# A change to a kernel

A Trainium2 kernel in Tile for eight cores. Each change is traced through the code before it is run; then its result is given, and at the end why.

## The inputs

From the reference program:

~~~python
D_MODEL = 2048
BATCH = 1
SEQ = 512
DEPTH = 1
A_HEAD_DIM = 128
A_WIDTH = D_MODEL // 2
A_HEADS = A_WIDTH // A_HEAD_DIM
A_CHUNK = 64
B_HEAD_DIM = 128
B_WIDTH = D_MODEL // 2
B_HEADS = B_WIDTH // B_HEAD_DIM
Q_BLOCK = 128
D_FF = -(-(8 * D_MODEL) // (3 * 256)) * 256
N_IN = 4 * A_WIDTH + 3 * B_WIDTH + B_HEADS + 2 * D_MODEL
RMS_EPS = 1e-6
kernel_name = "hgrn2_fox_gated_parallel_sandwich_block"
_drawn_inputs = setup_float32
def setup_float32(seed: int = 0) -> dict:
    key = jax.random.key(0)
    ks = jax.random.split(key, 14)
    f32 = jnp.float32
    def dense(k, fan_in, fan_out):
        return jax.random.normal(k, (DEPTH, fan_in, fan_out), f32) * fan_in ** -0.5
    def gain(k, n):
        return 1.0 + 0.02 * jax.random.normal(k, (DEPTH, n), f32)
    return {
        "x": jax.random.normal(ks[0], (BATCH, SEQ, D_MODEL), f32),
        "w_in": dense(ks[1], D_MODEL, N_IN),
        "b_fox_f": 0.1 * jax.random.normal(ks[2], (DEPTH, B_HEADS), f32),
        "hgrn_lb_logits": jax.random.normal(ks[3], (DEPTH + 1, A_WIDTH), f32),
        "hgrn_norm_w": gain(ks[4], A_HEAD_DIM),
        "w_up_a": dense(ks[5], A_WIDTH, D_MODEL),
        "w_up_b": dense(ks[6], B_WIDTH, D_MODEL),
        "w_o": dense(ks[7], D_MODEL, D_MODEL),
        "norm_mix_pre": gain(ks[8], D_MODEL),
        "norm_mix_post": gain(ks[9], D_MODEL),
        "norm_ffn_pre": gain(ks[10], D_MODEL),
        "norm_ffn_post": gain(ks[11], D_MODEL),
        "w_ffn_in": dense(ks[12], D_MODEL, 2 * D_FF),
        "w_ffn_down": dense(ks[13], D_FF, D_MODEL),
    }
def setup_float32(seed=0):
    import zlib
    import numpy as np
    out = dict(_drawn_inputs(seed))
    spreads = {}
    factors = {'b_fox_f': 3.012,
     'hgrn_norm_w': 5.039,
     'norm_mix_post': 3.387,
     'norm_ffn_pre': 3.452,
     'norm_ffn_post': 5.033}
    for name, (base, spread) in spreads.items():
        noise = np.random.default_rng([zlib.crc32(name.encode()), seed]).standard_normal(out[name].shape)
        drawn = base * np.exp(spread * noise) if base else spread * noise
        out[name] = __import__('jax').numpy.asarray(drawn.astype(out[name].dtype))
    for name, factor in factors.items():
        out[name] = (out[name] * factor).astype(out[name].dtype)
    return out
def setup_inputs():
    return {k: jnp.asarray(v).astype(jnp.bfloat16) for k, v in setup_float32(0).items()}
~~~

## The kernel

This version passes the check below.

~~~python
from contextlib import ExitStack
from concourse import mybir
import concourse.bass as bass
from concourse.masks import make_identity
ALL = ("core_a", "core_b", "hbm")
BF = mybir.dt.bfloat16
F32 = mybir.dt.float32
I32 = mybir.dt.int32
ACT = mybir.ActivationFunctionType
ALU = mybir.AluOpType
AX = mybir.AxisListType
S, D, HD, FF = 512, 2048, 128, 5632
EPS = 1e-6
def input_shard_spec():
    return {
        "b_fox_f": (None, ALL),
        "hgrn_lb_logits": (None, ALL),
        "w_up_a": (None, None, ALL),
        "w_up_b": (None, None, ALL),
        "w_o": (None, None, ALL),
        "w_ffn_down": (None, None, ALL),
        "norm_mix_post": (None, ALL),
        "norm_ffn_pre": (None, ALL),
        "norm_ffn_post": (None, ALL),
    }
def kernel(tc, ins, outs):
    nc = tc.nc
    out = outs[0]
    groups = [list(range(8))]
    V, A, G, T = nc.vector, nc.scalar, nc.gpsimd, nc.tensor
    with tc.sbuf_pool(name="sb", bufs=1) as sb, tc.psum_pool(name="ps", bufs=1) as ps:
        def st(shape, dt, name, tag=None, bufs=1):
            return sb.tile(shape, dt, name=name, tag=tag or name, bufs=bufs)
        cur = [sb]
        def et(shape, dt, name, tag=None, bufs=1):
            return cur[0].tile(shape, dt, name=name, tag=tag or name, bufs=bufs)
        NB = {"mm": 3, "hx": 2, "fx": 2, "up": 1}
        def pt(tag, name, dt=F32):
            return ps.tile([128, 512 if dt == F32 else 1024], dt, name=name, tag=tag, bufs=NB[tag])
        vecs = st([19, 128], BF, "vecs")
        nc.scalar.dma_start(out=vecs[0:16], in_=ins["norm_mix_pre"][0].rearrange("(k p) -> k p", p=128))
        nc.scalar.dma_start(out=vecs[16:18], in_=ins["hgrn_lb_logits"][:, :])
        nc.scalar.dma_start(out=vecs[18:19], in_=ins["hgrn_norm_w"][:, :])
        xs = st([128, 4, D], BF, "xs", tag="B")
        xv = ins["x"][0].rearrange("(c p) d -> p c d", p=128)
        w_in = ins["w_in"][0].rearrange("(k p) n -> p k n", p=128)
        w1 = st([128, 16, 900], BF, "w1", tag="W1")
        w2 = st([128, 16, 512], BF, "w2", tag="W2")
        for c in range(2):
            nc.sync.dma_start(out=xs[:, c], in_=xv[:, c])
        pid = nc.sync.partition_id()
        def wslice(dst, col0, width):
            nc.sync.dma_start(out=dst, in_=w_in[:, :, bass.ds(pid * width + col0, width)])
        wslice(w2[:, :, 0:256], 7176, 256)
        for c in range(2, 4):
            nc.sync.dma_start(out=xs[:, c], in_=xv[:, c])
        wslice(w1[:, :, 0:128], 1024, 128)
        wslice(w1[:, :, 128:256], 0, 128)
        wslice(w1[:, :, 256:384], 2048, 128)
        wslice(w1[:, :, 384:512], 6144, 128)
        wslice(w1[:, :, 512:640], 3072, 128)
        bf_b = st([128, 1], BF, "bf_b")
        with nc.allow_non_contiguous_dma(reason="single gate column"):
            wslice(w1[:, :, 640:641], 7168, 1)
            nc.sync.dma_start(out=bf_b[:], in_=ins["b_fox_f"][0].partition_broadcast(128))
        wslice(w1[:, :, 644:772], 4096, 128)
        wslice(w1[:, :, 772:900], 5120, 128)
        wslice(w2[:, :, 256:512], 9224, 256)
        wu = st([128, 2, 8, 256], BF, "wu")
        wo = st([128, 16, 256], BF, "wo")
        nc.sync.dma_start(out=wu[:, 0], in_=ins["w_up_a"][0].rearrange("(r p) c -> p r c", p=128))
        nc.sync.dma_start(out=wu[:, 1], in_=ins["w_up_b"][0].rearrange("(r p) c -> p r c", p=128))
        wpost = st([128, 256], BF, "wpost")
        wpre = st([128, 256], BF, "wpre")
        wfpost = st([128, 256], BF, "wfpost")
        xo = st([128, 4, 256], BF, "xo")
        with nc.allow_non_contiguous_dma(reason="small vectors"):
            nc.sync.dma_start(out=wpost[:], in_=ins["norm_mix_post"][0].partition_broadcast(128))
            nc.sync.dma_start(out=wpre[:], in_=ins["norm_ffn_pre"][0].partition_broadcast(128))
            nc.sync.dma_start(out=wfpost[:], in_=ins["norm_ffn_post"][0].partition_broadcast(128))
        nc.sync.dma_start(out=xo[:], in_=xv[:, :, bass.ds(pid * 256, 256)])
        wfi = ins["w_ffn_in"][0].rearrange("(k p) n -> p k n", p=128)
        wfs = {}
        def gate(dst, src):
            nc.sync.dma_start(out=dst, in_=src)
        def load_wf(i, t):
            wfs[i] = t
            ks = slice(4 * i, 4 * i + 4)
            for lo, n, off in ((0, 704, 0), (768, 640, FF), (704, 64, FF + 640)):
                nc.sync.dma_start(out=t[:, :, lo : lo + n], in_=wfi[:, ks, bass.ds(pid * 704 + off, n)])
        load_wf(0, st([128, 4, 1408], BF, "wf0"))
        ms = ExitStack()
        ms.enter_context(tc.manual_schedule())
        ident = st([128, 128], BF, "ident")
        make_identity(nc, ident[:])
        mhalf = st([128, 4], F32, "mhalf")
        G.memset(mhalf[:], -0.5)
        tri = st([128, 512], BF, "tri")
        negm = st([128, 128], BF, "negm")
        masks = st([128, 6, 32], F32, "masks")
        sD = st([128, 4, 128], BF, "sD")
        tio = st([128, 32], I32, "tio")
        G.iota(tio[:], pattern=[[1, 32]], base=0, channel_multiplier=0)
        pio = st([128, 32], I32, "pio")
        G.iota(pio[:], pattern=[[0, 32]], base=0, channel_multiplier=1)
        G.memset(tri[:], 1.0)
        G.affine_select(out=tri[:], in_=tri[:], pattern=[[1, 512]], compare_op=ALU.is_ge, fill=0.0, base=0, channel_multiplier=-1)
        G.memset(negm[:], 0.0)
        G.affine_select(out=negm[:], in_=negm[:], pattern=[[-1, 128]], compare_op=ALU.is_ge, fill=-1e30, base=0, channel_multiplier=1)
        G.memset(sD[:], 0.0)
        V.tensor_scalar(pio[:], pio[:], 31, None, op0=ALU.bitwise_and)
        xio = st([128, 32], I32, "xio")
        V.tensor_tensor(xio[:], tio[:], pio[:], op=ALU.bitwise_xor)
        gtm = st([128, 32], F32, "gtm")
        V.tensor_tensor(gtm[:], tio[:], pio[:], op=ALU.is_gt)
        for l in range(5):
            tmp = st([128, 32], I32, "mtmp", bufs=2)
            V.tensor_scalar(tmp[:], xio[:], l, None, op0=ALU.arith_shift_right)
            V.scalar_tensor_tensor(masks[:, l], tmp[:], 1.0, gtm[:], op0=ALU.is_equal, op1=ALU.mult)
        V.tensor_scalar(masks[:, 5], xio[:], 0.0, None, op0=ALU.is_equal)
        sspart = st([128, 4, 2], F32, "sspart")
        rx = st([128, 4], F32, "rx")
        xT = st([128, 16, S], BF, "xT", tag="C")
        NA = 1152
        jxs = st([128, 2, D], BF, "jxs", tag="D")
        def norm0(c):
            jA = jxs[:, c % 2]
            A.activation(jA[:, 0:NA], xs[:, c, 0:NA], ACT.Square, accum_out=sspart[:, c, 0:1])
            V.tensor_tensor_reduce(jA[:, NA:D], xs[:, c, NA:D], xs[:, c, NA:D], 1.0, 0.0, ALU.mult, ALU.add, sspart[:, c, 1:2])
            sv = st([128, 1], F32, "sv", tag="sv", bufs=2)
            V.tensor_scalar(sv[:], sspart[:, c, 0:1], sspart[:, c, 1:2], D * EPS, op0=ALU.add, op1=ALU.add)
            G.tensor_tensor(rx[:, c : c + 1], sv[:], mhalf[:, 0:1], op=ALU.pow)
            dg = st([128, 128], BF, "dg", tag="dg", bufs=2)
            G.tensor_scalar(dg[:], ident[:], rx[:, c : c + 1], float(D) ** 0.5, op0=ALU.mult, op1=ALU.mult)
            return dg
        def turn(c, dg):
            for k4 in range(4):
                tp = pt(("mm", "fx", "hx", "up")[k4], "tp")
                for k in range(4):
                    T.matmul(tp[:, k * 128 : k * 128 + 128], xs[:, c, (k4 * 4 + k) * 128 : (k4 * 4 + k + 1) * 128], dg[:], start=True, stop=True)
                tpv = tp[:].rearrange("p (k t) -> p k t", k=4)
                if k4 % 2 == 0 or (k4 == 3 and c % 2 == 1):
                    V.tensor_tensor(xT[:, k4 * 4 : k4 * 4 + 4, c * 128 : c * 128 + 128], tpv, wmp[:, k4 * 4 : k4 * 4 + 4].unsqueeze(2).to_broadcast([128, 4, 128]), op=ALU.mult)
                else:
                    for k in range(4):
                        A.activation(xT[:, k4 * 4 + k, c * 128 : c * 128 + 128], tpv[:, k], ACT.Copy, scale=wmp[:, k4 * 4 + k : k4 * 4 + k + 1])
        dg0 = norm0(0)
        pv = pt("hx", "pv")
        T.matmul(pv[:, 0:19], vecs[:], ident[0:19, 0:19], start=True, stop=True)
        fv = st([128, 19], F32, "fv")
        V.tensor_copy(fv[:], pv[:, 0:19])
        wmp = fv[:, 0:16]
        dg1 = norm0(1)
        turn(0, dg0)
        turn(1, dg1)
        dg2 = norm0(2)
        hnw = st([128, 1], F32, "hnw")
        V.tensor_scalar(hnw[:], fv[:, 18:19], 0.5 * float(HD) ** 0.5, None, op0=ALU.mult)
        lbd = st([128, 1], F32, "lbd")
        V.tensor_tensor(lbd[:], fv[:, 16:17], fv[:, 17:18], op=ALU.subtract)
        lbt = st([128, 1], F32, "lbt")
        A.activation(lbt[:], lbd[:], ACT.Tanh, scale=0.5)
        hop = st([128, 1], F32, "hop")
        V.tensor_scalar(hop[:], lbt[:], 0.25, 0.75, op0=ALU.mult, op1=ALU.add)
        hom = st([128, 1], F32, "hom")
        V.tensor_scalar(hom[:], lbt[:], -0.25, 0.25, op0=ALU.mult, op1=ALU.add)
        nhom = st([128, 1], F32, "nhom")
        V.tensor_scalar(nhom[:], hom[:], -1.0, None, op0=ALU.mult)
        bfx = st([128, 1], F32, "bfx")
        dg3 = norm0(3)
        ssxh = st([128, 4], F32, "ssxh")
        V.tensor_tensor(ssxh[:], sspart[:, :, 0], sspart[:, :, 1], op=ALU.add)
        V.tensor_scalar(ssxh[:], ssxh[:], 0.5, None, op0=ALU.mult)
        gs_t = st([128, 2, 2, S], BF, "gs_t")
        og = st([128, 2, 2, 8, 256], BF, "og", tag="D")
        mg = st([128, 2, 8, 2, 256], BF, "mg", tag="B")
        arG = st([128, 2, 8, 6], F32, "arG")
        mid = ExitStack()
        mb = mid.enter_context(tc.sbuf_pool(name="mid", bufs=1))
        def at(shape, dt, name, tag=None, bufs=1):
            return mb.tile(shape, dt, name=name, tag=tag or name, bufs=bufs)
        h2g = st([128, 2, 8, 2, 256], BF, "h2g", tag="C")
        x2 = at([128, 4, 256], F32, "x2")
        with tc.sbuf_pool(name="early", bufs=1) as eb:
            cur[0] = eb
            def hsl(h):
                return slice(256 * h, 256 * h + 256)
            def proj(dst, w, col, h):
                for k in range(16):
                    T.matmul(dst, w[:, k, col : col + 128], xT[:, k, hsl(h)], start=(k == 0), stop=(k == 15))
                    yield
            def gates(h, ab):
                p = pt("mm", "pg")
                pv2 = p[:].rearrange("p (m t) -> p m t", m=2)
                for m in range(2):
                    yield from proj(pv2[:, m], w2, ab * 256 + m * 128, h)
                t_ = at([128, 2, 256], BF, "gth")
                A.activation(t_[:], pv2, ACT.Tanh, scale=0.5)
                V.tensor_scalar(gs_t[:, :, ab, hsl(h)], t_[:], 0.5, 0.5, op0=ALU.mult, op1=ALU.add)
            fTs, qds, K0s, Q0s, ths = {}, {}, {}, {}, {}
            def proj_f(h):
                p = pt("mm", "pf")
                yield from proj(p[:, 0:256], w1, 0, h)
                th = et([128, 256], F32, "th")
                A.activation(th[:], p[:, 0:256], ACT.Tanh, scale=0.5)
                fT = et([128, 256], F32, "fT", bufs=2)
                V.tensor_scalar(fT[:], th[:], hom[:], hop[:], op0=ALU.mult, op1=ALU.add)
                K0 = et([128, 256], BF, f"K0{h}", tag=f"K{h}", bufs=2)
                V.tensor_scalar(K0[:], th[:], nhom[:], hom[:], op0=ALU.mult, op1=ALU.add)
                fTs[h], K0s[h] = fT, K0
            def proj_q(h):
                p = pt("mm", "pq")
                yield from proj(p[:, 0:256], w1, 128, h)
                qd = et([128, 256], BF, "qd", bufs=2)
                A.copy(qd[:], p[:, 0:256])
                Q0 = et([128, 256], BF, f"Q0{h}", tag=f"Q{h}", bufs=2)
                V.tensor_tensor(Q0[:], p[:, 0:256], fTs[h][:], op=ALU.mult)
                qds[h], Q0s[h] = qd, Q0
            vi = at([128, 4, 128], BF, "vi")
            sg = et([128, 4, 128], BF, "sg")
            zf = at([128, 4], F32, "zf")
            def proj_tok(c):
                p = pt("mm", "ptok")
                for k in range(16):
                    T.matmul(p[:, 0:385], xT[:, k, c * 128 : c * 128 + 128], w1[:, k, 256:641], start=(k == 0), stop=(k == 15))
                    yield
                V.tensor_scalar(zf[:, c : c + 1], p[:, 384:385], bfx[:], None, op0=ALU.add)
                tg = et([128, 128], F32, "tg", bufs=2)
                A.activation(tg[:], p[:, 256:384], ACT.Tanh, scale=0.5)
                V.tensor_copy(vi[:, c], p[:, 0:128])
                A.copy(vb[:, c], p[:, 128:256])
                V.scalar_tensor_tensor(sg[:, c], tg[:], 1.0, p[:, 256:384], op0=ALU.add, op1=ALU.mult)
            def proj_bqk(h):
                p = pt("mm", "pbq")
                yield from proj(p[:, 0:256], w1, 644, h)
                V.tensor_scalar(bq[:, hsl(h)], p[:, 0:256], HD ** -0.5, None, op0=ALU.mult)
                p2 = pt("mm", "pbk")
                yield from proj(p2[:, 0:256], w1, 772, h)
                V.tensor_copy(bk[:, hsl(h)], p2[:, 0:256])
            sB1 = at([128, 2, 128], BF, "sB1")
            sB2 = at([128, 2, 256], BF, "sB2")
            K8 = {}
            def hgrn_levels(h):
                pd = pt("hx", "pd")
                pdv = pd[:, 0:384].rearrange("p (l c t) -> p l c t", l=6, c=2)
                pm5 = pd[:, 384:448].rearrange("p (c t) -> p c t", c=2)
                pm = pt("hx", "pm")
                pm6 = pm[:, 0:128].rearrange("p (c t) -> p c t", c=2)
                pn = pm[:, 128:256]
                def small(l, kl, ql):
                    for c in range(2):
                        for j in range(4):
                            o = c * 128 + j * 32
                            T.matmul(pdv[32 * j : 32 * j + 32, l, c, :], kl[:, o : o + 32], ql[:, o : o + 32], start=True, stop=True)
                K, Q = [K0s[h]], [Q0s[h]]
                tot = fTs[h]
                small(5, K[0], qds[h])
                for l in range(8):
                    if l < 5:
                        small(l, K[l], Q[l])
                    elif l == 5:
                        for c in range(2):
                            for i in range(2):
                                o = c * 128 + 64 * i
                                T.matmul(pm5[64 * i : 64 * i + 32, c, :], K[5][:, o : o + 32], Q[5][:, o + 32 : o + 64], start=True, stop=True)
                    elif l == 6:
                        for c in range(2):
                            o = c * 128
                            T.matmul(pm6[0:64, c, :], K[6][:, o : o + 64], Q[6][:, o + 64 : o + 128], start=True, stop=True)
                    else:
                        T.matmul(pn, K[7][:, 0:128], Q[7][:, 128:256], start=True, stop=True)
                    B = 1 << l
                    n2 = 256 // (2 * B)
                    tv = tot[:].rearrange("p (n two) -> p n two", two=2)
                    def halves(t):
                        return t[:].rearrange("p (n two b) -> p n two b", two=2, b=B)
                    if l < 7 or h == 1:
                        Qn = et([128, 256], BF, f"Q{l + 1}{h}", tag=f"Q{h}", bufs=2)
                        q0, q1 = halves(Q[l]), halves(Qn)
                        V.tensor_tensor(q1[:, :, 1, :], q0[:, :, 1, :], tv[:, :, 0:1].to_broadcast([128, n2, B]), op=ALU.mult)
                        G.tensor_copy(q1[:, :, 0, :], q0[:, :, 0, :])
                        Q.append(Qn)
                    if l < 7 or h == 0:
                        Kn = et([128, 256], BF, f"K{l + 1}{h}", tag=f"K{h}", bufs=2)
                        k0, k1 = halves(K[l]), halves(Kn)
                        V.tensor_tensor(k1[:, :, 0, :], k0[:, :, 0, :], tv[:, :, 1:2].to_broadcast([128, n2, B]), op=ALU.mult)
                        G.tensor_copy(k1[:, :, 1, :], k0[:, :, 1, :])
                        K.append(Kn)
                    if l < 7:
                        tn = et([128, n2], F32, f"tot{l}")
                        V.tensor_tensor(tn[:], tv[:, :, 0], tv[:, :, 1], op=ALU.mult)
                        tot = tn
                    fill(LV if l < 5 else LV + 1)
                c0 = slice(2 * h, 2 * h + 2)
                dm = et([128, 6, 2, 32], BF, "dm")
                V.tensor_tensor(dm[:], pdv, masks[:].unsqueeze(2).to_broadcast([128, 6, 2, 32]), op=ALU.mult)
                dsum = et([128, 2, 32], F32, "dsum")
                V.tensor_reduce(dsum[:], dm[:].rearrange("p l c t -> p c t l"), axis=AX.X, op=ALU.add)
                for i in range(2):
                    V.tensor_copy(sD[64 * i : 64 * i + 32, c0, 64 * i + 32 : 64 * i + 64], pm5[64 * i : 64 * i + 32])
                for j in range(4):
                    G.tensor_copy(sD[32 * j : 32 * j + 32, c0, 32 * j : 32 * j + 32], dsum[32 * j : 32 * j + 32])
                A.copy(sD[0:64, c0, 64:128], pm6[0:64])
                A.copy(sB1[:, h], pn)
                if h == 0:
                    K8[0] = K[8]
                else:
                    pn2 = pt("hx", "pn2")
                    for i in range(2):
                        T.matmul(pn2[:, i * 256 : i * 256 + 256], K8[0][:, i * 128 : i * 128 + 128], Q[8][:], start=True, stop=True)
                    A.copy(sB2[:], pn2[:].rearrange("p (i t) -> p i t", i=2))
            oaTs, obTs = {}, {}
            oaps = {}
            def hgrn_out1(h):
                poa = pt("hx", "poa")
                ssa = et([128, 2], F32, "ssa")
                for c2 in range(2):
                    c = 2 * h + c2
                    terms = [(sD[:, c], vi[:, c])]
                    if h == 1:
                        for j in range(2):
                            terms.append((sB2[:, j, c2 * 128 : c2 * 128 + 128], vi[:, j]))
                    if c2 == 1:
                        terms.append((sB1[:, h], vi[:, c - 1]))
                    for n, (l_, r_) in enumerate(terms):
                        T.matmul(poa[:, c2 * 128 : c2 * 128 + 128], l_, r_, start=(n == 0), stop=(n == len(terms) - 1))
                for c2 in range(2):
                    jk = et([128, 128], BF, "jk", bufs=2)
                    A.activation(jk[:], poa[:, c2 * 128 : c2 * 128 + 128], ACT.Square, accum_out=ssa[:, c2 : c2 + 1])
                V.tensor_scalar(ssa[:], ssa[:], HD * EPS, None, op0=ALU.add)
                ra = et([128, 2], F32, "ra")
                G.tensor_tensor(ra[:], ssa[:], mhalf[:, 0:2], op=ALU.pow)
                oaps[h] = (poa, ra)
            def hgrn_out2(h):
                poa, ra = oaps[h]
                oa = et([128, 2, 128], BF, "oa")
                tpo = pt("hx", "tpo", BF)
                for c2 in range(2):
                    V.scalar_tensor_tensor(oa[:, c2], poa[:, c2 * 128 : c2 * 128 + 128], ra[:, c2 : c2 + 1], sg[:, 2 * h + c2], op0=ALU.mult, op1=ALU.mult)
                    T.transpose(tpo[:, c2 * 128 : c2 * 128 + 128], oa[:, c2], ident[:])
                oaT = et([128, 256], BF, f"oaT{h}")
                V.tensor_scalar(oaT[:], tpo[:, 0:256], hnw[:], None, op0=ALU.mult)
                oaTs[h] = oaT
            vb = at([128, 4, 128], BF, "vb")
            bq = at([128, S], BF, "bq")
            bk = at([128, S], BF, "bk")
            once = {}
            def fox_tiles():
                if not once:
                    once["cum"] = et([128, S], F32, "cum")
                    once["lfb"] = et([128, 2, 4, 128], BF, "lfb")
                return once["cum"], once["lfb"]
            lzs = {}
            def fox_gate1(h):
                c0 = slice(2 * h, 2 * h + 2)
                az = et([128, 2], F32, "az")
                A.activation(az[:], zf[:, c0], ACT.Abs)
                ez = et([128, 2], F32, "ez")
                A.activation(ez[:], az[:], ACT.Exp, scale=-1.0)
                lz = et([128, 2], F32, "lz")
                A.activation(lz[:], ez[:], ACT.Ln, bias=1.0)
                lzs[h] = lz
            def fox_gate2(h):
                c0 = slice(2 * h, 2 * h + 2)
                lz = lzs[h]
                cum, lfb = fox_tiles()
                lf = et([128, 2], F32, "lf")
                V.scalar_tensor_tensor(lf[:], zf[:, c0], 0.0, lz[:], op0=ALU.min, op1=ALU.subtract)
                lfh = et([128, 2], BF, "lfh")
                V.tensor_copy(lfh[:], lf[:])
                lfl = et([128, 2], F32, "lfl")
                V.tensor_tensor(lfl[:], lf[:], lfh[:], op=ALU.subtract)
                V.tensor_copy(lfb[:, 0, c0], lfh[:].unsqueeze(2).to_broadcast([128, 2, 128]))
                V.tensor_copy(lfb[:, 1, c0], lfl[:].unsqueeze(2).to_broadcast([128, 2, 128]))
            def fox_cum(h):
                cum, lfb = fox_tiles()
                pc = pt("fx", "pc")
                nj = 2 * h + 2
                for j in range(nj):
                    lo = max(0, 128 * j - 256 * h)
                    off = max(0, 256 * h - 128 * j)
                    for e in range(2):
                        T.matmul(pc[:, lo:256], lfb[:, e, j], tri[:, off : off + 256 - lo], start=(j == 0 and e == 0), stop=(j == nj - 1 and e == 1))
                V.tensor_copy(cum[:, hsl(h)], pc[:, 0:256])
            def fox_attn(h):
                cum, lfb = fox_tiles()
                pT = et([128, 4, 256], BF, "pT")
                nj = 2 * h + 2
                pes = []
                for c in range(2 * h, 2 * h + 2):
                    w = (c + 1) * 128
                    pS = pt("fx", "pS")
                    T.matmul(pS[:, 0:w], bq[:, c * 128 : c * 128 + 128], bk[:, 0:w], start=True, stop=False)
                    T.matmul(pS[:, c * 128 : w], ident[:], negm[:], start=False, stop=True)
                    sc = et([128, S], F32, "sc", bufs=2)
                    mx = et([128, 1], F32, "mx", bufs=2)
                    V.tensor_tensor_reduce(sc[:, 0:w], pS[:, 0:w], cum[:, 0:w], 1.0, -3.0e38, ALU.subtract, ALU.max, mx[:])
                    nmx = et([128, 1], F32, "nmx", bufs=2)
                    V.tensor_scalar(nmx[:], mx[:], -1.0, None, op0=ALU.mult)
                    pe = et([128, S], BF, "pe", bufs=2)
                    sme = et([128, 1], F32, "sme", bufs=2)
                    A.activation(pe[:, 0:w], sc[:, 0:w], ACT.Exp, bias=nmx[:], accum_out=sme[:])
                    pes.append((pe, sme))
                    fill(5)
                fill(3 + 2 * h)
                for c in range(2 * h, 2 * h + 2):
                    w = (c + 1) * 128
                    pe, sme = pes[c - 2 * h]
                    rsm = et([128, 1], F32, "rsm", bufs=2)
                    V.reciprocal(rsm[:], sme[:])
                    V.tensor_scalar(pe[:, 0:w], pe[:, 0:w], rsm[:], None, op0=ALU.mult)
                    tpp = pt("fx", "tpp", BF)
                    for j in range(c + 1):
                        T.transpose(tpp[:, j * 128 : j * 128 + 128], pe[:, j * 128 : j * 128 + 128], ident[:])
                    o = (c - 2 * h) * 128
                    A.copy(pT[:, 0 : c + 1, o : o + 128], tpp[:, 0:w].rearrange("p (j t) -> p j t", t=128))
                    fill(5)
                pob = pt("fx", "pob")
                for j in range(nj):
                    lo = 128 if j == nj - 1 else 0
                    T.matmul(pob[:, lo:256], vb[:, j], pT[:, j, lo:256], start=(j == 0), stop=(j == nj - 1))
                obT = et([128, 256], BF, f"obT{h}")
                A.copy(obT[:], pob[:, 0:256])
                obTs[h] = obT
            mTs, parts = {}, {}
            pus = {}
            def up_mm(h, m):
                pu = pt(("up", "fx")[m], "pu")
                puv = pu[:].rearrange("p (a t) -> p a t", a=2)
                for a in range(2):
                    for r in range(8):
                        T.matmul(puv[:, a], wu[:, a, r, m * 128 : m * 128 + 128], og[:, h, a, r, :], start=(r == 0), stop=(r == 7))
                pus[h, m] = puv
            def up_ev(h, m):
                if m == 0:
                    mTs[h] = at([128, 2, 256], BF, "mT", bufs=2)
                mT, puv = mTs[h], pus[h, m]
                m12 = at([128, 2, 256], F32, "m12")
                V.tensor_tensor(m12[:], puv, gs_t[:, m, :, hsl(h)], op=ALU.mult)
                V.tensor_tensor(mT[:, m], m12[:, 0], m12[:, 1], op=ALU.add)
            def send_m(h, sem):
                inc = cc.remote_dma_broadcast_einops(mg[:, h], mTs[h][:], remote_sem=sem, repeat="R p m f -> S p R m f")
                cc.wait_inc(sem, inc, acquire=[mg[:, h]])
            def out_proj(h, c2):
                if c2 == 0:
                    parts[h] = at([128, 2, 3], F32, f"part{h}")
                part = parts[h]
                c = 2 * h + c2
                po = pt(("up", "fx")[c2], "po")
                for r in range(8):
                    for m in range(2):
                        T.matmul(po[:, 0:256], mg[:, h, r, m, c2 * 128 : c2 * 128 + 128], wo[:, 2 * r + m, :], start=(r == 0 and m == 0), stop=(r == 7 and m == 1))
                        yield
                j1 = at([128, 256], BF, "j1", tag="jA", bufs=2)
                A.activation(j1[:], po[:, 0:256], ACT.Square, scale=RH, accum_out=part[:, c2, 0:1])
                V.tensor_tensor(x2[:, c], po[:, 0:256], wpost[:], op=ALU.mult)
                j2 = at([128, 256], BF, "j2", tag="jV")
                V.tensor_tensor_reduce(j2[:], x2[:, c], xo[:, c], 1.0, 0.0, ALU.mult, ALU.add, part[:, c2, 1:2])
                j3 = at([128, 256], BF, "j3", tag="jA", bufs=2)
                A.activation(j3[:], x2[:, c], ACT.Square, scale=RH, accum_out=part[:, c2, 2:3])
                V.tensor_scalar(part[:, c2, 0:1], part[:, c2, 0:1], D * EPS / 16, None, op0=ALU.add)
            def send_ar(h, sem):
                inc = cc.remote_dma_broadcast_einops(arG[:, h], parts[h][:].rearrange("p a b -> p (a b)"), remote_sem=sem, repeat="R p f -> S p R f")
                cc.wait_inc(sem, inc, acquire=[arG[:, h]])
            h2Ts = {}
            RH = 0.5 ** 0.5
            r2s = {}
            def norm2a(h):
                sm = at([128, 2, 3], F32, f"sm{h}")
                V.tensor_reduce(sm[:].rearrange("p a b -> p (a b)"), arG[:, h].rearrange("p r f -> p f r"), axis=AX.X, op=ALU.add)
                r1 = at([128, 2], F32, f"r1{h}")
                G.tensor_tensor(r1[:], sm[:, :, 0], mhalf[:, 0:2], op=ALU.pow)
                u1 = at([128, 2], F32, f"u1{h}")
                V.tensor_tensor(u1[:], sm[:, :, 2], r1[:], op=ALU.mult)
                V.tensor_tensor(u1[:], u1[:], sm[:, :, 1], op=ALU.add)
                V.tensor_tensor(u1[:], u1[:], r1[:], op=ALU.mult)
                V.tensor_tensor(u1[:], u1[:], ssxh[:, 2 * h : 2 * h + 2], op=ALU.add)
                V.tensor_scalar(u1[:], u1[:], 0.0, D * EPS / 2, op0=ALU.max, op1=ALU.add)
                r2 = at([128, 2], F32, f"r2{h}")
                G.tensor_tensor(r2[:], u1[:], mhalf[:, 0:2], op=ALU.pow)
                for c2 in range(2):
                    c = 2 * h + c2
                    V.scalar_tensor_tensor(x2[:, c], x2[:, c], r1[:, c2 : c2 + 1], xo[:, c], op0=ALU.mult, op1=ALU.add)
                r2s[h] = r2
            def norm2b(h):
                r2 = r2s[h]
                h2T = at([128, 2, 256], BF, f"h2T{h}")
                h2s = []
                for c2 in range(2):
                    h2 = at([128, 256], BF, "h2", bufs=2)
                    V.scalar_tensor_tensor(h2[:], x2[:, 2 * h + c2], r2[:, c2 : c2 + 1], wpre[:], op0=ALU.mult, op1=ALU.mult)
                    h2s.append(h2)
                for c2 in range(2):
                    tph = pt("hx", "tph", BF)
                    tphv = tph[:, 0:256].rearrange("p (m t) -> p m t", m=2)
                    for m in range(2):
                        T.transpose(tphv[:, m], h2s[c2][:, m * 128 : m * 128 + 128], ident[:])
                    if c2 == 0:
                        A.copy(h2T[:, :, 0:128], tphv)
                    else:
                        V.tensor_copy(h2T[:, :, 128:256], tphv)
                h2Ts[h] = h2T
            def send_h2(h, sem):
                inc = cc.remote_dma_broadcast_einops(h2g[:, h], h2Ts[h][:], remote_sem=sem, repeat="R p m f -> S p R m f")
                cc.wait_inc(sem, inc, acquire=[h2g[:, h]])
            def send_o(h, i):
                t = (oaTs, obTs)[i][h]
                inc = cc.remote_dma_broadcast_einops(og[:, h, i], t[:], remote_sem=cc.sems[2 * h + i], repeat="R p f -> S p R f")
                cc.wait_inc(cc.sems[2 * h + i], inc, acquire=[og[:, h, i]])
            done = set()
            def stream(*items):
                for name, g in items:
                    yield from g
                    done.add(name)
            dense = [None]
            def fill(n):
                for _ in range(n):
                    if next(dense[0], 0) == 0:
                        return
            def until(name):
                while name not in done:
                    if next(dense[0], 0) == 0:
                        return
            def run(g):
                for _ in g:
                    pass
            def take(g, n):
                for _ in range(n):
                    next(g)
                    yield
            def out_both(h):
                yield from out_proj(h, 0)
                yield from out_proj(h, 1)
            LV = 3
            g0 = gates(0, 0)
            run(take(g0, 16))
            turn(2, dg2)
            run(g0)
            turn(3, dg3)
            run(proj_f(0))
            run(gates(1, 0))
            run(proj_q(0))
            V.tensor_copy(bfx[:], bf_b[:])
            b1 = ExitStack()
            cc = b1.enter_context(tc.collective(replica_groups=groups, shared_outs=[og[:], mg[:, 0], arG[:, 0]], sems=6, stream="a"))
            g1 = gates(1, 1)
            dense[0] = stream(
                ("f1", proj_f(1)), ("t0", proj_tok(0)), ("t1", proj_tok(1)), ("b0", proj_bqk(0)), ("q1", proj_q(1)),
                ("g0", gates(0, 1)), ("t2", proj_tok(2)), ("t3", proj_tok(3)), ("b1", proj_bqk(1)), ("gx", take(g1, 16)),
                ("wo", out_both(0)), ("g1", g1),
            )
            fill(6)
            hgrn_levels(0)
            until("t1")
            fill(8)
            hgrn_out1(0)
            fox_gate1(0)
            fill(12)
            hgrn_out2(0)
            send_o(0, 0)
            fox_gate2(0)
            until("b0")
            fill(3)
            fox_cum(0)
            fill(4)
            fox_attn(0)
            for w_ in (wpost, wpre, wfpost):
                V.tensor_scalar(w_[:], w_[:], 32.0, None, op0=ALU.mult)
            fill(4)
            send_o(0, 1)
            gate(wo[0:1, 0, 0:8], obTs[0][0:1, 0:8])
            nc.sync.dma_start(out=wo[:], in_=ins["w_o"][0].rearrange("(r p) c -> p r c", p=128))
            load_wf(1, st([128, 4, 1408], BF, "wf1"))
            until("q1")
            fill(4)
            hgrn_levels(1)
            until("g0")
            up_mm(0, 0)
            up_mm(0, 1)
            up_ev(0, 0)
            up_ev(0, 1)
            fill(8)
            send_m(0, cc.sems[4])
            wf2 = st([128, 4, 1408], BF, "wf2")
            gate(wf2[0:1, 0, 0:8], mTs[0][0:1, 1, 0:8])
            load_wf(2, wf2)
            until("t3")
            fill(8)
            hgrn_out1(1)
            fox_gate1(1)
            fill(14)
            hgrn_out2(1)
            send_o(1, 0)
            fox_gate2(1)
            until("b1")
            fill(2)
            fox_cum(1)
            fill(4)
            fox_attn(1)
            fill(3)
            send_o(1, 1)
            until("wo")
            fill(10)
            send_ar(0, cc.sems[5])
            until("g1")
            b1.close()
        with tc.sbuf_pool(name="late", bufs=1, reuse_waits="tile") as lb:
            cur[0] = lb
            wf3 = lb.tile([128, 4, 1408], BF, name="wf3", tag="wf3", bufs=1)
            load_wf(3, wf3)
            wd = st([128, 44, 256], BF, "wd", tag="W1")
            ac0 = st([128, 44, 256], BF, "ac0", tag="D")
            ac1 = st([128, 28, 256], BF, "ac1", tag="W2")
            acB = st([128, 8224], BF, "acB", tag="B")
            ac2 = acB[:, 0:4096].rearrange("p (n f) -> p n f", n=16)
            fogt = [acB[:, 4096:8224].rearrange("p (c r f) -> p c r f", c=2, r=8), lb.tile([128, 2, 8, 258], BF, name="fog1", tag="fog1", bufs=1)[:]]
            x2g = [st([128, 2, 8, 256], BF, "x2g0", tag="wu"), st([128, 2, 8, 256], BF, "x2g1", tag="wo")]
            grp = [(ac0[:, 0:24], ac0[:, 24:40], ac0[:, 40:44]), (ac1[:, 0:24], ac2, ac1[:, 24:28])]
            def act_tile(h, n):
                if n < 24:
                    return grp[h][0][:, n]
                if n < 40:
                    return grp[h][1][:, n - 24]
                return grp[h][2][:, n - 40]
            sends, flushing = [], [False]
            def send(f):
                if flushing[0]:
                    f()
                else:
                    sends.append(f)
            def ffn(h):
                acts = et([128, 5, 256], BF, f"acts{h}")
                actm = et([64, 256], BF, f"actm{h}")
                def ffn_mm(p, col):
                    for k in range(16):
                        T.matmul(p, wfs[k // 4][:, k % 4, col : col + 128], h2g[:, h, k // 2, k % 2, :], start=(k == 0), stop=(k == 15))
                        yield
                def glu(dst, gt, up_, n):
                    tuu = at([128, 2, 256], F32, "tuu", tag="m12")
                    tt, uu = tuu[:, 0], tuu[:, 1]
                    A.activation(tt[0:n], gt, ACT.Tanh, scale=0.5)
                    V.scalar_tensor_tensor(uu[0:n], tt[0:n], 1.0, gt, op0=ALU.add, op1=ALU.mult)
                    V.scalar_tensor_tensor(dst, uu[0:n], 0.5, up_, op0=ALU.mult, op1=ALU.mult)
                def send_mixed():
                    sem = cc.sems[4 * h]
                    inc = cc.remote_dma_broadcast_einops(grp[h][2], actm[:], remote_sem=sem, repeat="R (j p) f -> S (R p) j f", sizes={"j": 4})
                    cc.wait_inc(sem, inc, acquire=[grp[h][2]])
                def send_acts(q):
                    def f():
                        lo, hi = ((0, 3), (3, 5))[q]
                        o = grp[h][q]
                        sem = cc.sems[4 * h + 1 + q]
                        inc = cc.remote_dma_broadcast_einops(o.rearrange("p (i r) f -> p i r f", r=8), acts[:, lo:hi], remote_sem=sem, repeat="R p i f -> S p i R f")
                        cc.wait_inc(sem, inc, acquire=[o])
                    return f
                def send_x2():
                    sem = cc.sems[4 * h + 3]
                    x2b = at([128, 2, 256], BF, "x2b", tag="mT", bufs=2)
                    A.copy(x2b[:], x2[:, 2 * h : 2 * h + 2])
                    inc = cc.remote_dma_broadcast_einops(x2g[h][:], x2b[:], remote_sem=sem, repeat="R p c f -> S p c R f")
                    cc.wait_inc(sem, inc, acquire=[x2g[h][:]])
                p = pt("mm", "pgu")
                yield from ffn_mm(p[:, 0:256], 640)
                glu(actm[:], p[0:64, 0:256], p[64:128, 0:256], 64)
                todo = [send_mixed]
                for i in range(5):
                    p = pt("mm", "pgu")
                    yield from ffn_mm(p[:, 0:256], i * 128)
                    for f in todo:
                        send(f)
                    todo = []
                    yield from ffn_mm(p[:, 256:512], 768 + i * 128)
                    glu(acts[:, i], p[:, 0:256], p[:, 256:512], 128)
                    todo += {0: [], 1: [], 2: [send_acts(0)], 3: [send_x2], 4: [send_acts(1)]}[i]
                left[h] = todo
            left = {}
            with tc.collective(replica_groups=groups, shared_outs=[mg[:, 1], arG[:, 1], h2g[:]], sems=4, stream="b") as cc:
                up_mm(1, 0)
                norm2a(0)
                up_mm(1, 1)
                norm2b(0)
                send_h2(0, cc.sems[2])
                up_ev(1, 0)
                up_ev(1, 1)
                send_m(1, cc.sems[0])
                dense[0] = stream(("A", ffn(0)))
                fill(34)
                run(out_both(1))
                fill(12)
                send_ar(1, cc.sems[1])
                fill(24)
                norm2a(1)
                fill(18)
                norm2b(1)
                fill(6)
                send_h2(1, cc.sems[3])
            gate(wd[0:1, 0, 0:8], h2Ts[1][0:1, 0, 0:8])
            wdv = ins["w_ffn_down"][0].rearrange("(r q) c -> r q c", r=8)
            wd5 = wd[:, 0:40, :].rearrange("p (i r) c -> p i r c", r=8)
            for r in range(8):
                nc.sync.dma_start(out=wd5[:, :, r, :], in_=wdv[r, 0:640].rearrange("(i p) c -> p i c", p=128))
            for r in range(8):
                nc.sync.dma_start(out=wd[16 * r : 16 * r + 16, 40:44, :], in_=wdv[r, 640:704].rearrange("(j p) c -> p j c", p=16))
            with tc.collective(replica_groups=groups, shared_outs=[ac0[:], ac1[:], ac2, x2g[0][:], x2g[1][:], fogt[0], fogt[1]], sems=12, stream="c") as cc:
                for f in sends:
                    f()
                flushing[0] = True
                until("A")
                dense[0] = stream(("B", ffn(1)))
                fill(6)
                for f in left[0]:
                    f()
                until("B")
                yos = st([128, 4, 8, 256], BF, "yos", tag="C")
                yts = st([128, 4, 4, 256], BF, "yts", tag="wf1")
                ov = out[0].rearrange("(c p) d -> c p d", p=128)
                def tail1(c, pdn):
                    j4 = et([128, 256], BF, "j4", bufs=2)
                    fw = et([128, 258], BF, "fw", bufs=2)
                    fp = et([128, 1], F32, "fp", bufs=2)
                    A.activation(j4[:], pdn[:, 0:256], ACT.Square, scale=RH, accum_out=fp[:])
                    V.tensor_tensor(fw[:, 0:256], pdn[:, 0:256], wfpost[:], op=ALU.mult)
                    V.tensor_copy(fw[:, 256:257], fp[:])
                    V.scalar_tensor_tensor(fw[:, 257:258], fp[:], D * EPS / 16, fw[:, 256:257], op0=ALU.add, op1=ALU.subtract)
                    fg = fogt[c // 2][:, c % 2]
                    inc = cc.remote_dma_broadcast_einops(fg, fw[:], remote_sem=cc.sems[8 + c], repeat="R p f -> S p R f")
                    cc.wait_inc(cc.sems[8 + c], inc, acquire=[fg])
                def tail2(c):
                    h, c2 = c // 2, c % 2
                    fg, xg, yo, yt = fogt[h][:, c2], x2g[h][:, c2], yos[:, c], yts[:, c]
                    fs = et([128, 1], F32, "fs", bufs=2)
                    V.tensor_reduce(fs[:], fg[:, :, 256:258], axis=AX.XY, op=ALU.add)
                    rf = et([128, 1], F32, "rf", bufs=2)
                    G.tensor_tensor(rf[:], fs[:], mhalf[:, 0:1], op=ALU.pow)
                    A.activation(yt[:, 0:2], fg[:, 2:4, 0:256], ACT.Copy, scale=rf[:])
                    A.activation(yt[:, 2:4], fg[:, 6:8, 0:256], ACT.Copy, scale=rf[:])
                    V.scalar_tensor_tensor(yo[:, 0:2], fg[:, 0:2, 0:256], rf[:], xg[:, 0:2], op0=ALU.mult, op1=ALU.add)
                    V.tensor_tensor(yo[:, 2:4], yt[:, 0:2], xg[:, 2:4], op=ALU.add)
                    nc.sync.dma_start(out=ov[c, :, 0:1024], in_=yo[:, 0:4].rearrange("p r f -> p (r f)"))
                    V.scalar_tensor_tensor(yo[:, 4:6], fg[:, 4:6, 0:256], rf[:], xg[:, 4:6], op0=ALU.mult, op1=ALU.add)
                    V.tensor_tensor(yo[:, 6:8], yt[:, 2:4], xg[:, 6:8], op=ALU.add)
                    nc.scalar.dma_start(out=ov[c, :, 1024:2048], in_=yo[:, 4:8].rearrange("p r f -> p (r f)"))
                for c in range(4):
                    h, c2 = c // 2, c % 2
                    pdn = pt("mm", "pdn")
                    order = [*range(40, 44), *range(0, 40)]
                    for i, n in enumerate(order):
                        T.matmul(pdn[:, 0:256], act_tile(h, n)[:, c2 * 128 : c2 * 128 + 128], wd[:, n, :], start=(i == 0), stop=(i == 43))
                        if c == 0 and i == 5:
                            for f in left[1]:
                                f()
                        if c > 0 and i == 30:
                            tail2(c - 1)
                    tail1(c, pdn)
                tail2(3)
        mid.close()
        ms.close()
~~~

## The check

Each version is built for the chip and then run in the instruction-level simulator with its race detector on. The run must end, and the outputs must be finite and agree with the reference within bounds. A version can fail by a data race, a semaphore race, a deadlock, NaN or inf, wrong values, a read of memory that it has not written, or a refusal by the build. The simulator fills memory that was never written with NaN and refuses most reads of bytes that still belong to an earlier tile. Tile gives a tile its slot at its first write; tiles of one tag take their slots in the order in which the code first writes them, while other ready work may be reordered; a deadlock over slots is found when the kernel is built.

## Change 1, to the kernel above

~~~diff
--- before.py
+++ after.py
@@ -305,7 +305,7 @@
                 if h == 0:
                     K8[0] = K[8]
                 else:
-                    pn2 = pt("hx", "pn2")
+                    pn2 = pt("fx", "pn2")
                     for i in range(2):
                         T.matmul(pn2[:, i * 256 : i * 256 + 256], K8[0][:, i * 128 : i * 128 + 128], Q[8][:], start=True, stop=True)
                     A.copy(sB2[:], pn2[:].rearrange("p (i t) -> p i t", i=2))
@@ -402,7 +402,7 @@
                     A.activation(pe[:, 0:w], sc[:, 0:w], ACT.Exp, bias=nmx[:], accum_out=sme[:])
                     pes.append((pe, sme))
                     fill(5)
-                fill(3 + 2 * h)
+                fill(10 + 2 * h)
                 for c in range(2 * h, 2 * h + 2):
                     w = (c + 1) * 128
                     pe, sme = pes[c - 2 * h]
@@ -533,7 +533,7 @@
                 yield from out_proj(h, 1)
             LV = 3
             g0 = gates(0, 0)
-            run(take(g0, 16))
+            run(take(g0, 22))
             turn(2, dg2)
             run(g0)
             turn(3, dg3)
@@ -543,19 +543,18 @@
             V.tensor_copy(bfx[:], bf_b[:])
             b1 = ExitStack()
             cc = b1.enter_context(tc.collective(replica_groups=groups, shared_outs=[og[:], mg[:, 0], arG[:, 0]], sems=6, stream="a"))
-            g1 = gates(1, 1)
             dense[0] = stream(
                 ("f1", proj_f(1)), ("t0", proj_tok(0)), ("t1", proj_tok(1)), ("b0", proj_bqk(0)), ("q1", proj_q(1)),
-                ("g0", gates(0, 1)), ("t2", proj_tok(2)), ("t3", proj_tok(3)), ("b1", proj_bqk(1)), ("gx", take(g1, 16)),
-                ("wo", out_both(0)), ("g1", g1),
+                ("g0", gates(0, 1)), ("t2", proj_tok(2)), ("t3", proj_tok(3)), ("wo", out_both(0)),
+                ("b1", proj_bqk(1)), ("g1", gates(1, 1)),
             )
-            fill(6)
+            until("f1")
             hgrn_levels(0)
             until("t1")
             fill(8)
             hgrn_out1(0)
             fox_gate1(0)
-            fill(12)
+            fill(15)
             hgrn_out2(0)
             send_o(0, 0)
             fox_gate2(0)
@@ -579,7 +578,7 @@
             up_mm(0, 1)
             up_ev(0, 0)
             up_ev(0, 1)
-            fill(8)
+            fill(6)
             send_m(0, cc.sems[4])
             wf2 = st([128, 4, 1408], BF, "wf2")
             gate(wf2[0:1, 0, 0:8], mTs[0][0:1, 1, 0:8])
@@ -592,16 +591,18 @@
             hgrn_out2(1)
             send_o(1, 0)
             fox_gate2(1)
+            until("wo")
+            fill(10)
+            send_ar(0, cc.sems[5])
             until("b1")
+            norm2a(0)
             fill(2)
             fox_cum(1)
             fill(4)
+            norm2b(0)
             fox_attn(1)
             fill(3)
             send_o(1, 1)
-            until("wo")
-            fill(10)
-            send_ar(0, cc.sems[5])
             until("g1")
             b1.close()
         with tc.sbuf_pool(name="late", bufs=1, reuse_waits="tile") as lb:
@@ -675,16 +676,15 @@
                 left[h] = todo
             left = {}
             with tc.collective(replica_groups=groups, shared_outs=[mg[:, 1], arG[:, 1], h2g[:]], sems=4, stream="b") as cc:
+                send_h2(0, cc.sems[2])
                 up_mm(1, 0)
-                norm2a(0)
+                up_ev(1, 0)
                 up_mm(1, 1)
-                norm2b(0)
-                send_h2(0, cc.sems[2])
-                up_ev(1, 0)
                 up_ev(1, 1)
+                dense[0] = stream(("A", ffn(0)))
+                fill(8)
                 send_m(1, cc.sems[0])
-                dense[0] = stream(("A", ffn(0)))
-                fill(34)
+                fill(44)
                 run(out_both(1))
                 fill(12)
                 send_ar(1, cc.sems[1])
@@ -719,8 +719,8 @@
                     fw = et([128, 258], BF, "fw", bufs=2)
                     fp = et([128, 1], F32, "fp", bufs=2)
                     A.activation(j4[:], pdn[:, 0:256], ACT.Square, scale=RH, accum_out=fp[:])
+                    V.tensor_copy(fw[:, 256:257], fp[:])
                     V.tensor_tensor(fw[:, 0:256], pdn[:, 0:256], wfpost[:], op=ALU.mult)
-                    V.tensor_copy(fw[:, 256:257], fp[:])
                     V.scalar_tensor_tensor(fw[:, 257:258], fp[:], D * EPS / 16, fw[:, 256:257], op0=ALU.add, op1=ALU.subtract)
                     fg = fogt[c // 2][:, c % 2]
                     inc = cc.remote_dma_broadcast_einops(fg, fw[:], remote_sem=cc.sems[8 + c], repeat="R p f -> S p R f")
@@ -749,9 +749,10 @@
                         if c == 0 and i == 5:
                             for f in left[1]:
                                 f()
-                        if c > 0 and i == 30:
+                        if 0 < c < 3 and i == 30:
                             tail2(c - 1)
                     tail1(c, pdn)
+                tail2(2)
                 tail2(3)
         mid.close()
         ms.close()
~~~

### Trace

1. Hunks in order.
- `pn2` moves from PSUM tag `hx` (2 bufs) to `fx` (2 bufs).
- The mid fill in `fox_attn` goes from `3 + 2*h` to `10 + 2*h`.
- `take(g0, 16)` becomes `take(g0, 22)` ahead of `turn(2, dg2)`.
- The stream puts `wo` before `b1`; `g1` is no longer split.
- `fill(6)` becomes `until("f1")`; `fill(12)` becomes `fill(15)`; `fill(8)` before `send_m(0)` becomes `fill(6)`.
- `send_ar(0)` moves earlier; `norm2a(0)` and `norm2b(0)` move into collective "a", under the `early` pool.
- In "b", `send_h2(0)` comes first, the `up_*` calls are reordered, and `fill(8)` and `fill(44)` surround `send_m(1)`.
- In `tail1`, the copy to `fw[:, 256:257]` precedes the product.
- `tail2(2)` runs after `tail1(3)`.

2. Does `pn2` on `fx` meet a holder that is freed only later? Before `hgrn_levels(1)` the `fx` users are `pc`, `pS`, `tpp` and `pob` of half 0, each read by V or A in code already written. The next one is `pu` of `up_mm(0, 1)`, after `A.copy(sB2[:], ...)`. The stream uses `fx` only inside `wo`, so whether `wo` can start during `hgrn_levels(1)` needs the count in step 4. Shape is unchanged: 512 fp32 columns, one bank.

3. `take(g0, 22)`: the `pg` tile has `pv2[:, 0]` finished and 6 of 16 matmuls of `pv2[:, 1]` issued when `turn(2)` starts. `turn` takes one tile each of `mm`, `fx`, `hx`, `up`; `pg` holds one of three `mm` slots, so the open group sits alone in its bank. `turn(2)` writes xT columns 256..383, while `gates(0, 0)` reads 0..255. No overlap.

4. The central question: can the stream enter `wo`, which reads `mg[:, 0]`, before `send_m(0)` writes the wait? Yields: f1 16, t0 32, t1 48, b0 80, q1 96, g0 128, t2 144, t3 160, then `wo` from 161.
- `until("f1")` marks the name on the next pull: 17.
- `hgrn_levels(0)` pulls 5·3 + 3·4 = 27: 44.
- `until("t1")`: 49; `fill(8)`: 57; `fill(15)`: 72; `until("b0")`: 81.
- `fill(3)`, `fill(4)`: 88. `fox_attn(0)` pulls 5+5+10+5+5 = 30: 118.
- `fill(4)`: 122; `until("q1")` is already met; `fill(4)`: 126.
- `hgrn_levels(1)`: 153; `until("g0")` is met; `fill(6)`: 159.

159 is below 161, so t3 has 15 matmuls out when `send_m(0, cc.sems[4])` is written. `wo` is entered at 161, by `until("t3")`. The old `fill(8)` would have reached 161; the cut to 6 matches. This also answers step 2.

5. Data needed at each consumer. `hgrn_out1(0)` at 57 has t0 and t1 evacuated (49). `fox_cum(0)` reads `lfb[:, :, 0:2]`. `fox_attn(0)` follows b0 (81). `hgrn_levels(1)` follows q1 and f1. `up_ev(0, ·)` reads `gs_t` of `gates(0, 1)`, whose evacuation is emitted at pull 129, within `hgrn_levels(1)`. All are written earlier in the code.

6. `wo` from 161: `fill(8)` gives 169, `fill(14)` gives 183. `out_proj(0, 0)` ends its 16 matmuls at 176 on `up`, whose earlier `pu` was read by `up_ev(0, 0)`. Pull 177 starts `po` on `fx`; 7 matmuls are out by 183. `hgrn_out1(1)` and `hgrn_out2(1)` use `hx` only. `until("wo")` reaches 193, which emits the last evacuation, so `parts[0]` is complete before `send_ar(0)`. No `fx` request falls while that `po` is open besides itself. Weights: the `wo` load was issued after `send_o(0, 1)`, and `wpost` was scaled by 32 beforehand.

7. A cross-core stall? PE now waits for `mg[:, 0]` before the `hgrn_out1(1)` matmuls. The peers' `send_m(0)` depends on `mTs[0]`, all written before that point on each identical core. The same holds for V waiting for `arG[:, 0]` in `norm2a(0)`: `send_ar(0)` needs only earlier code. Every wait points back in code order, so no cycle forms.

8. `norm2a(0)` reads `arG[:, 0]`, `ssxh`, `x2[:, 0:2]`, `xo`. `send_ar(0)` carries `acquire=[arG[:, h]]` and precedes it within "a", which lists `arG[:, 0]` in `shared_outs`. `norm2b(0)` uses `hx` after `tpo` of half 1 was read; the two `tph` fit in two slots and each is copied out. GpSimd touches only SBUF there.

9. After it: `until("b1")` leaves g1 at 1; `fill(2)`, `fill(4)` give 7; `fox_attn(1)` offers 5+5+12+5+5 = 32, which exhausts g1 and runs its evacuation. `bq`, `bk`, `vb` halves are ready since b1 and t3 are done. `until("g1")` then finds the name set.

10. Space, as mid tiles now get slots while `early` lives. In bytes: sb tags 164192 (B 16448, W1 28800, D 22528, three wf 33792 and the rest). mid in full, both halves: 19808. early 28192. Sum 212192, against about 208 KiB as the Trainium skill's SBUF page gives for the usable size. It fits by about 600 with every mid tag counted; `late` is smaller at 27968.

11. Collective "b": `send_h2(0)` reads `h2Ts[0]`, written by `norm2b(0)` in "a". `h2g` shares tag C with xT; xT's last readers (b1, g1) are emitted before `b1.close()`, and `h2g[:]` is in `shared_outs`. The handshake itself is not printed. `ffn(0)` starts after `cc.wait_inc(..., acquire=[h2g[:, h]])`. Semaphores 2, 0, 1, 3 still carry one transfer each.

12. `up_ev(1, 0)` reads its `pu` before `up_mm(1, 1)`; tags differ (`up`, `fx`). `m12` is shared with `tuu`, but the first `glu` comes at pull 17, after both `up_ev`. Pulls in "b": 8+44+12+24+18+6 = 112 of 176, so `ffn(0)` does not run out; its sends go to `sends` until "c". `out_both(1)` uses `up` and `fx` while `pgu` holds `mm`.

13. `tail1`: columns 256 and 0..255 of `fw` are disjoint, and `fw[:, 257:258]` still follows the copy it reads; Tile tracks that. `tail2` runs for 0 (c=1), 1 (c=2), then 2 and 3: each once, each after its own `wait_inc`. `fw` of c=2 needs only the earlier send of c=0.

14. Weighing: no fault found. The riskiest new access is the `wo` read of `mg[:, 0]`, closed by the count 159 < 161 ahead of `send_m(0, cc.sems[4])`. Second is the early `arG[:, 0]` read, closed by the moved `send_ar(0, cc.sems[5])`. The residual doubt is the unprinted collective handshake. The forecast is a pass.

Verdict before the run: it passes the check (chance of passing: 88 in 100).

### Result

The version passed the check.

## Why change 1 passed

A near version read memory that it had not written, or went out of bounds:

~~~text
concourse.bass_interp.WorkerFailure: Worker process crashed during simulation: 1 (exit code 1), 3 (exit code 1), 5 (exit code 1)
Worker 1 raised RuntimeError: Attempt to read data for sbuf tensor mg_297 (id: 56) accessed memory that's potentially conflicting with
- xs_104 (line 33, id: 7)
(The other workers' errors are in this exception's `raised`, and on stderr.)
~~~

From that version to this one:

~~~diff
--- before.py
+++ after.py
@@ -579,5 +579,5 @@
             up_ev(0, 0)
             up_ev(0, 1)
-            fill(8)
+            fill(6)
             send_m(0, cc.sems[4])
             wf2 = st([128, 4, 1408], BF, "wf2")
~~~

The easiest place to break is the first `out_proj(0, 0)` matmul, which reads `mg[:, 0]`. `cc.wait_inc(sem, inc, acquire=[mg[:, h]])` stops no engine by itself: of this core's reads and writes of `mg[:, h]`, only those that are written after it wait for the count, so that matmul must be emitted after `send_m(0, cc.sems[4])`.

This change puts `wo` directly behind `t3`, so `wo` begins at pull 161. The stream stands at 126 before `hgrn_levels(1)` and at 153 after its 27 pulls. `until("g0")` adds none, because g0 was marked at 129. `fill(6)` ends at 159, inside `t3`. Then `send_m(0, cc.sems[4])` is written, and `until("t3")` makes pull 161.

The near version differs only in `fill(8)`. It reaches 161 before `send_m`, so the `mg` read is emitted with no wait. `mg` and `xs` share tag "B", and the message names that pair: a read of `mg_297` over bytes conflicting with `xs_104`. In the kernel before the change, `b1` and `gx` stood between `t3` and `wo`, so `fill(8)` could not reach it.

On a chip. No chip run of this version is shown, and a pass in the simulator leaves that open.

The trace in hindsight. The forecast was right. Step 4 decided it: the counts 126, 153, 159 and 161 recount exactly, and its remark that `fill(8)` reaches 161 is what the near version's run shows.

Step 2 is incomplete: "the `fx` users are `pc`, `pS`, `tpp` and `pob` of half 0" omits `tp` of `turn`, which takes `fx` at `k4` 1. Those four-group tiles are read by `A.activation` in the same loop, so the conclusion stands.

The counts of steps 6, 9 and 12 and the sums of step 10 (164192, 19808, 28192, 27968) recount correctly. Step 11 left the handshake open as unprinted. The pass settles that doubt, and the margin of about 600 bytes, for the simulator and build only.

To carry over. When a change reorders a generator stream that is pulled by fill counts, count pulls to the first matmul that reads a remotely written buffer, and check that the `cc.wait_inc` acquiring it is written before that pull.
